# A change to a kernel

A Trainium2 kernel in raw Bass. Each change is traced through the code before it is run; then its result is given, and at the end why.

## The inputs

From the reference program:

~~~python
D_MODEL = 1024
BATCH = 1
SEQ = 512
DEPTH = 1
GRID_W = 64
CTX_LEN = 256
D_MIX = D_MODEL
HEAD_DIM = 64
RW_W = D_MIX // 4
RW_H = RW_W // HEAD_DIM
RW_DH = HEAD_DIM
RW_LW = 64
RW_LA = 64
RW_LG = 128
NA_W = D_MIX // 2
NA_H = NA_W // HEAD_DIM
NA_KR = 8
NA_KC = 16
SC_W = D_MIX - RW_W - NA_W
SC_K = 3
PEER_H = 8
PEER_NKEYS = 128
PEER_N = PEER_NKEYS * PEER_NKEYS
PEER_DQ = 256
PEER_TOPK = 16
PEER_CHUNK = 128
NORM_EPS = 1e-6
GN_EPS = 64e-5
NEG_INF = -1e30
IN_SPLITS = (RW_W, RW_W, RW_W, 2 * RW_LW, 2 * RW_LA, RW_LG, NA_W, NA_W, NA_W, SC_W, SC_W, SC_W)
D_IN = sum(IN_SPLITS)
DEPTH_2 = 2
MEM_LEN = 256
ROPE_THETA = 10000.0
BLOCK = 128
SWA_HEADS = 8
SWA_KV_HEADS = 2
SWA_WINDOW = 128
MLA_HEADS = 8
MLA_Q_RANK = 384
MLA_KV_RANK = 256
MLA_NOPE_DIM = 64
MLA_ROPE_DIM = 32
MLA_V_DIM = 64
A_Q = SWA_HEADS * HEAD_DIM
A_KV = SWA_KV_HEADS * HEAD_DIM
EVEN_IN = A_Q + 2 * A_KV + MLA_Q_RANK + MLA_KV_RANK + MLA_ROPE_DIM
DIL_HEADS = D_MODEL // HEAD_DIM
X_HEADS = 4
def setup_inputs(seed=0):
    out = dict(first_inputs(seed))
    for name, value in second_inputs(seed + 1).items():
        if name != "x":
            out[name + "_2"] = value
    return out
def setup_inputs(seed=0):
    import zlib
    import numpy as np
    out = dict(_drawn_inputs(seed))
    spreads = {}
    factors = {'norm1_g': 6.08,
     'norm2_g': 8.0,
     'rw_w_up': 8.0,
     'rw_a0': 8.0,
     'rw_a_up': 2.726,
     'rw_k_k': 8.0,
     'rw_k_a': 8.0,
     'rw_lnx_g': 8.0,
     'na_rpb': 8.0,
     'l0_mix_norm_2': 8.0,
     'l0_sinks_2': 8.0,
     'l0_q_norm_2': 8.0,
     'l0_kv_norm_2': 8.0,
     'l0_x_norm_2': 8.0,
     'l0_mem_norm_2': 8.0,
     'l0_ffn_norm_2': 6.38,
     'l1_mix_norm_2': 8.0,
     'l1_x_norm_2': 8.0,
     'l1_mem_norm_2': 8.0,
     'l1_ffn_norm_2': 19.692,
     'final_norm_2': 7.886}
    for name, (base, spread) in spreads.items():
        noise = np.random.default_rng([zlib.crc32(name.encode()), seed]).standard_normal(out[name].shape)
        drawn = base * np.exp(spread * noise) if base else spread * noise
        out[name] = jnp.asarray(drawn.astype(out[name].dtype))
    for name, factor in factors.items():
        out[name] = (out[name] * factor).astype(out[name].dtype)
    return out
~~~

## The kernel

This version passes the check below. Parts that the changes do not touch are left out, as marked.

~~~python
from contextlib import ExitStack
import numpy as np
import concourse.bass as bass
from concourse import mybir
F32 = mybir.dt.float32
U32 = mybir.dt.uint32
I32 = mybir.dt.int32
ACT = mybir.ActivationFunctionType
ALU = mybir.AluOpType
AX = mybir.AxisListType.X
P = 128
D = 1024
# ... lines 13 to 26 left out
    def __init__(self, sem, step=1):
        self.sem, self.step, self.value, self.at = sem, step, 0, {}
    def up(self, key):
        self.value += self.step
        assert self.at.setdefault(key, self.value) == self.value, key
        return self.sem, self.step
# ... lines 33 to 40 left out
    def wait_ge(self, signal, key):
        if not self.counting:
            v = signal.at[key]
            if self.met.get(signal, 0) < v:
                self.met[signal] = v
                self.e.wait_ge(signal.sem, v)
    def up(self, signal, key=None):
        self.steps += 1
        self.latest = signal, (self.steps if key is None else key)
        return signal.up(self.latest[1])
    def in_order(self):
        if self.latest:
            self.wait_ge(*self.latest)
    def claim(self, place, signal, key):
        if place in self.over:
            self.wait_ge(*self.over[place])
        self.over[place] = signal, key
# ... lines 58 to 80 left out
def constants():
# ... lines 82 to 102 left out
    c["cols"] = np.stack([np.tile(f64, 4), inv96, np.full(P, 1e-6), np.full(P, 64e-5),
# ... lines 104 to 106 left out
    mult = ((dist >= 0) & (dist <= 128)).astype(int) + ((dist >= 0) & (dist % 4 == 0)) \
# ... lines 108 to 112 left out
    for tile in (0, 1, 3):
        ci = (NA_SPAN * tile + p % NA_SPAN)[:, None]
        cj = NA_FIRST[tile] + np.arange(NA_KEYS)[None, :]
        c0 = np.clip(ci - 8, 0, 48)
# ... lines 117 to 155 left out
    k.bank = [PS[:, 512 * b:512 * b + 512] for b in range(8)]
# ... lines 157 to 162 left out
    k.ident, k.ones, k.headones = k.K["ident"], k.K["ones"], k.K["headones"]
# ... lines 164 to 202 left out
    a.S = [A.take(width) for _ in range(2)]
    a.PT = [A.take(width) for _ in range(2)]
    a.O = [A.take(P) for _ in range(TT)]
    a.small = A.take(4, 8)
# ... lines 207 to 244 left out
    S, na = k.S, k.na
# ... lines 246 to 254 left out
    S, I, na = k.S, k.I, k.na
# ... lines 256 to 261 left out
    for n, (dst, src) in enumerate(k.rows_of):
# ... lines 263 to 283 left out
    S = k.S
# ... lines 285 to 322 left out
    S = k.S
    for tag, dst, n in (("x", k.XT, T), ("ctx", k.HC, TC)):
# ... lines 325 to 350 left out
    S, na = k.S, k.na
    p.e.memset(k.ROWS, 0.0).then_inc(*p.up(S.rows_zeroed, 0))
    for tag, dst, n in (("x", k.XT, T), ("ctx", k.HC, TC)):
# ... lines 354 to 359 left out
    for tag, src, dst, r in (("lat", k.XT, k.HT, k.rstd), ("ctx", k.HC, k.HC, k.rstd_ctx)):
# ... lines 361 to 379 left out
    S, na = k.S, k.na
# ... lines 381 to 385 left out
    S = k.S
# ... lines 387 to 401 left out
    S = k.S
# ... lines 403 to 405 left out
        ins = p.e.matmul(k.bank[7][:, 2 * f:2 * f + 2], k.ada_sum[:, f // 4, f % 4 * P:f % 4 * P + P], k.ones[:, 0:2], start=True,
                         stop=True, skip_group_check=True)
    ins.then_inc(*p.up(S.ada_turned, 1))
def ada_rest_dve(k, p):
    S = k.S
# ... lines 411 to 418 left out
        ins = p.e.matmul(k.bank[b][0:m, 0:n], k.W[slot][:, c, 0:m], rhs(c), start=c == 0, stop=c == c_n - 1,
                         skip_group_check=True)
# ... lines 421 to 423 left out
    for j, (c0, w, n, src) in enumerate(pieces):
# ... lines 425 to 470 left out
    S = k.S
# ... lines 472 to 480 left out
def attention_pe(k, p, a):
    S = k.S
    run(a.prep_pe(k, p, a, 0))
    barrier(k, p, a.name + "<")
    for i in range(a.n):
        work = Work(a.prep_pe(k, p, a, i + 1) if i + 1 < a.n else None)
        units = a.units(i)
        for step, u in attention_order(a):
# ... lines 489 to 501 left out
            tile, c0, w, _, _, va, _ = units[u]
# ... lines 503 to 523 left out
                p.claim(("bank", a.store), (S.act_stored, S.dve_stored)[tile % 2], key)
                p.e.transpose(k.bank[a.store][:, 0:P], a.O[tile], k.ident).then_inc(*p.up(S.store_filled, key))
    barrier(k, p, a.name + ">")
def attention_act(k, p, a):
    S = k.S
    run(a.prep_act(k, p, a, 0))
    barrier(k, p, a.name + "<")
    for i in range(a.n):
        work = Work(a.prep_act(k, p, a, i + 1) if i + 1 < a.n else None)
        units = a.units(i)
        for step, u in attention_order(a):
# ... lines 535 to 548 left out
            if step == "scores":
                s, cols = a.S[u % 2], a.small[:, u % 4, :]
# ... lines 551 to 565 left out
            elif step == "store" and tile % 2 == 0:
# ... lines 567 to 570 left out
def attention_dve(k, p, a):
    S = k.S
# ... lines 573 to 575 left out
    for i in range(a.n):
        work = Work(a.prep_dve(k, p, a, i + 1) if i + 1 < a.n else None)
        units = a.units(i)
        for step, u in attention_order(a):
# ... lines 580 to 594 left out
            tile, c0, w, _, _, _, bias = units[u]
            cols = a.small[:, u % 4, :]
# ... lines 597 to 626 left out
            elif step == "store" and tile % 2 == 1:
# ... lines 628 to 633 left out
    a.scores, a.weights, a.out, a.store = (0, 1), (2, 3), 4, 5
def two_heads(a, units):
    a.units = units
# ... lines 637 to 640 left out
        ins = p.e.matmul(k.bank[b][0:m, 0:n], k.W[slot][:, c, 0:m], rhs(c), start=c == 0, stop=c == c_n - 1,
                         skip_group_check=True)
# ... lines 643 to 652 left out
        ins = p.e.transpose(k.bank[b][:, j * P:j * P + P], v_f[:, j * P:j * P + P], k.ident)
# ... lines 654 to 658 left out
def rotary_act(k, p, m, raw, b, scale, key, former=None, n=T):
# ... lines 660 to 664 left out
def rotary_pe(k, p, m, rot, raw, b, key, n=T):
# ... lines 666 to 669 left out
def rotary_dve(k, p, m, raw, parts, cos, sin, b, key, n=T):
# ... lines 671 to 676 left out
    S, na = k.S, k.na
# ... lines 678 to 686 left out
    S, na = k.S, k.na
# ... lines 688 to 711 left out
    S = k.S
# ... lines 713 to 727 left out
    S = k.S
    for j, dst in enumerate((a.q_n, a.k_n, a.v_f)):
        for part, (c0, n) in enumerate(((0, T), (T, TC))[:2 if j else 1]):
# ... lines 731 to 753 left out
    S = k.S
    for j in range(3):
        for part, (c0, n) in enumerate(((0, T), (T, TC))[:2 if j else 1]):
# ... lines 757 to 766 left out
    S = k.S
# ... lines 768 to 776 left out
    S = k.S
# ... lines 778 to 792 left out
    a.dst = lambda i, tile: k.OT[:, i + 2, :].rearrange("p (r c) -> p r c", c=GW)[:, :, NA_SPAN * tile:NA_SPAN * tile + NA_SPAN]
# ... lines 794 to 802 left out
    S, rw = k.S, k.rw
# ... lines 804 to 904 left out
    S, rw, I = k.S, k.rw, k.I
# ... lines 906 to 914 left out
    S, rw = k.S, k.rw
# ... lines 916 to 919 left out
        for b, (c0, w) in enumerate(HALVES):
# ... lines 921 to 956 left out
    S, rw, cg = k.S, k.rw, k.cg
# ... lines 958 to 998 left out
    S, rw, cg = k.S, k.rw, k.cg
# ... lines 1000 to 1031 left out
    S, rw = k.S, k.rw
# ... lines 1033 to 1046 left out
    S = k.S
# ... lines 1048 to 1098 left out
def chunk_pe(k, p, c):
    S, rw = k.S, k.rw
    B, nk, x = rw.sets[c % 2], 2 if c >= 4 else 1, c // 2 % 2
    KR = B.KR[x]
    def products(step, name, left, right, signal, w=64):
# ... lines 1104 to 1112 left out
    def values(a, s):
# ... lines 1114 to 1146 left out
    S, rw = k.S, k.rw
# ... lines 1148 to 1160 left out
    S, rw = k.S, k.rw
# ... lines 1162 to 1180 left out
    S, rw = k.S, k.rw
# ... lines 1182 to 1189 left out
    S, rw = k.S, k.rw
# ... lines 1191 to 1202 left out
    for step, name, dst in ((3, "Bt", B.Bt), (4, "Kt", B.Kt), (5, "Vt", B.Vt)):
# ... lines 1204 to 1214 left out
    S, rw = k.S, k.rw
# ... lines 1216 to 1233 left out
    for step, name, mask, dst, rows in ((1, "M1", "m_bk", B.NT, B.M1R), (2, "M2", "m_kk", B.M2, B.M2R)):
# ... lines 1235 to 1255 left out
    S, rw = k.S, k.rw
    B, latent = rw.sets[c % 2], c >= 4
    def level(l, dst, signal, key=None):
# ... lines 1259 to 1289 left out
    S, rw = k.S, k.rw
# ... lines 1291 to 1301 left out
        ins = p.e.matmul(corner(k, slot, a, s), KR[HEAD[a], s, 0, :], S0[HEAD[a], s, :], start=False, stop=True,
                         skip_group_check=True)
# ... lines 1304 to 1310 left out
        ins = p.e.matmul(corner(k, slot, a, s), B.Tb[HEAD[a], s, :], rw.RH[HEAD[a], s, :], start=True, stop=True,
                         skip_group_check=True)
# ... lines 1313 to 1320 left out
        ins = p.e.matmul(corner(k, slot, a, s), B.Bt[HEAD[a], s, :], rw.U[HEAD[a], s, :], start=False, stop=True,
                         skip_group_check=True)
    ins.then_inc(*p.up(S.state_filled, (c, "sum" if c >= 4 else "last")))
def outputs_pe(k, p, c):
    S, rw = k.S, k.rw
# ... lines 1326 to 1336 left out
        ins = p.e.matmul(corner(k, slot, a, s), rw.U[HEAD[a], s, :], B.M1R[HEAD[a], s, :], start=False, stop=True,
                         skip_group_check=True)
# ... lines 1339 to 1341 left out
    S, rw = k.S, k.rw
# ... lines 1343 to 1363 left out
    S, rw = k.S, k.rw
# ... lines 1365 to 1376 left out
        both = [part(k, p, c), part(k, p, c + 1)]
# ... lines 1378 to 1390 left out
    S, rw = k.S, k.rw
# ... lines 1392 to 1394 left out
        ins = p.e.matmul(k.bank[4 + h][:, TH * g:TH * g + TH], k.headones, rw.YT[:, g, half(h)], start=True, stop=True,
                         skip_group_check=True)
    ins.then_inc(*p.up(S.head_filled, ("mean", h)))
def heads_spread_pe(k, p, h):
    S, rw = k.S, k.rw
# ... lines 1400 to 1404 left out
    S, rw = k.S, k.rw
# ... lines 1406 to 1413 left out
    S, rw, cg = k.S, k.rw, k.cg
# ... lines 1415 to 1444 left out
def first_out_pe(k, p):
    S = k.S
    rest = range(2, DC)
# ... lines 1448 to 1458 left out
    S = k.S
# ... lines 1460 to 1471 left out
    S = k.S
# ... lines 1473 to 1479 left out
    S = k.S
# ... lines 1481 to 1484 left out
    S = k.S
# ... lines 1486 to 1488 left out
        ins = p.e.matmul(k.bank[7][:, 0:TH], k.ones, k.HT[:, c, half(h)], start=c == 0, stop=c == DC - 1, skip_group_check=True)
    ins.then_inc(*p.up(S.norm_filled, ("norm2", h)))
def norm2_root_act(k, p, h):
    S = k.S
# ... lines 1493 to 1495 left out
def norm2_shift_act(k, p, h):
    S = k.S
    for c in range(DC):
        x = k.HT[:, c, half(h)]
        p.wait_ge(S.normed, (("norm2", h), c))
        p.e.activation(x, x, ACT.Identity, bias=k.mod[:, 24 + c, 0:1]).then_inc(*p.up(S.act_scaled, (("norm2", h), c)))
def norm2_inverse_dve(k, p, h):
    S = k.S
    r = k.rstd[:, half(h)]
    p.wait_ge(S.norm_root, ("norm2", h))
    p.e.reciprocal(r, r).then_inc(*p.up(S.vector_step))
def norm2_scale_dve(k, p, h):
    S = k.S
# ... lines 1509 to 1512 left out
def rows_pe(k, p, h):
    S = k.S
    p.wait_ge(S.act_scaled, (("norm2", h), DC - 1))
# ... lines 1516 to 1522 left out
def rows_act(k, p, h):
    S = k.S
    for t in range(2):
        for part in range(2):
            key = "peer", 2 * h + t, part
            p.wait_ge(S.transposes_filled, key)
            p.e.activation(k.peer.H2[:, 2 * h + t, T * part:T * part + T], k.bank[2 * t + part], ACT.Copy).then_inc(
# ... lines 1530 to 1621 left out
    S = k.S
# ... lines 1623 to 1650 left out
def scores_pe(k, p, q):
    S, e = k.S, k.peer
    h, t0, t1 = CHOICES[q]
    ws, ks, _, _ = choice_buffers(k, q)
    cols = slice(t0 * P, t1 * P)
    def query(j, cs):
# ... lines 1657 to 1659 left out
        for c in cs:
            if q == 0 and j == 0:
                p.wait_ge(S.act_scaled, (("norm2", 0), c))
# ... lines 1663 to 1665 left out
    def keys(j):
        p.wait_ge(S.landed(f"w{2 + j}"), ("keys", q, j))
        p.claim(("bank", 6), S.subkeys_ready, (q, j))
        p.e.transpose(k.bank[6][:, 0:P], ks[j], k.ident).then_inc(*p.up(S.keys_turned, (q, j)))
    def scores(j):
# ... lines 1671 to 1685 left out
def scores_act(k, p, q):
    S, e = k.S, k.peer
    h, t0, t1 = CHOICES[q]
    cols = slice(t0 * P, t1 * P)
    for j in range(2):
# ... lines 1691 to 1693 left out
        p.e.activation(e.Q[:, j, cols], k.bank[4][:, cols], ACT.Copy).then_inc(*p.up(S.query_ready, (q, j)))
        p.wait_ge(S.keys_turned, (q, j))
        p.e.activation(e.KTr[:, j, :], k.bank[6][:, 0:P], ACT.Copy).then_inc(*p.up(S.subkeys_ready, (q, j)))
# ... lines 1697 to 1700 left out
        p.e.activation(flat(e.SC[j])[:, cols], k.bank[5][:, cols], ACT.Copy).then_inc(*p.up(S.key_scores, (q, j)))
# ... lines 1702 to 1712 left out
    for key, ts in [((0, t), slice(t, t + 1)) for t in range(2)] if q == 0 else [(q, slice(*CHOICES[q][1:]))]:
# ... lines 1714 to 1752 left out
    S = k.S
# ... lines 1754 to 1782 left out
def chosen_dve(k, p, q, t0, t1, key, costs):
    S, e = k.S, k.peer
    h, n, ts = CHOICES[q][0], t1 - t0, slice(t0, t1)
    _, _, CA, EQ = choice_buffers(k, q)
    p.in_order()
    p.e.tensor_copy(e.I1f[:, :, ts], e.I1[:, :, ts]).then_inc(*p.up(S.vector_step))
    for t in range(t0, t1):
        p.in_order()
        p.e.tensor_tensor(CA[:, t, :].rearrange("p (i j) -> p i j", j=16), e.V1[:, 0, t, :, None].to_broadcast([P, 16, 16]),
                          e.V1[:, 1, t, None, :].to_broadcast([P, 16, 16]), ALU.add).then_inc(*p.up(S.vector_step))
# ... lines 1793 to 1795 left out
    for j in range(2):
# ... lines 1797 to 1802 left out
        p.e.tensor_tensor(e4, e.PF[:, ts, :, None].to_broadcast([P, n, 16, 16]),
                          e.iota[:, None, None, :].to_broadcast([P, n, 16, 16]), ALU.is_equal).then_inc(*p.up(S.vector_step))
        yield next(costs)
        p.in_order()
        p.e.tensor_tensor(e4, e4, e.I1f[:, j, ts, None, :].to_broadcast([P, n, 16, 16]), ALU.mult).then_inc(*p.up(S.vector_step))
        p.in_order()
        p.e.tensor_reduce(e.SEL[:, j, ts], e4, AX, ALU.add).then_inc(*p.up(S.vector_step))
        yield next(costs)
    p.in_order()
    p.e.scalar_tensor_tensor(out=e.SEL[:, 0, ts], in0=e.SEL[:, 0, ts], scalar=128.0, in1=e.SEL[:, 1, ts], op0=ALU.mult,
                             op1=ALU.add).then_inc(*p.up(S.vector_step))
    p.in_order()
    p.e.tensor_copy(e.IDX[h][:, ts], e.SEL[:, 0, ts]).then_inc(*p.up(S.experts_chosen, key))
    p.e.tensor_tensor(e.E[:, ts], e.TS[:, ts], e.TS[:, ts, 0:1].to_broadcast([P, n, 16]), ALU.subtract).then_inc(
# ... lines 1817 to 1819 left out
    p.e.tensor_reduce(e.SUM[:, ts], e.E[:, ts], AX, ALU.add).then_inc(*p.up(S.vector_step))
    p.in_order()
    p.e.reciprocal(e.SUM[:, ts], e.SUM[:, ts]).then_inc(*p.up(S.vector_step))
    p.in_order()
    p.e.tensor_tensor(e.G[h][:, ts], e.E[:, ts], e.SUM[:, ts, None].to_broadcast([P, n, 16]), ALU.mult).then_inc(*p.up(S.vector_step))
# ... lines 1825 to 1840 left out
    S, e = k.S, k.peer
    tables = {"u": k.I["peer_u"][0], "v": k.I["peer_v"][0]}
    for slot, key in gathers():
# ... lines 1844 to 1847 left out
        elif j in on_pe(t):
# ... lines 1849 to 1892 left out
    S, e = k.S, k.peer
# ... lines 1894 to 1905 left out
                        p.claim(("bank", b), S.tile_added, (t, half))
# ... lines 1907 to 1911 left out
def peer_act(k, p):
    S, e = k.S, k.peer
    old, x = {}, 0
    first_scores_act(k, p)
    for n, combine, dots, between in peer_steps(k, p, window_act, beside_act, second_act):
        for j in range(KN):
            if combine and j in on_pe(combine[1]):
# ... lines 1919 to 1923 left out
                p.e.activation(e.diag[x % 4], k.ident, ACT.Copy, scale=e.AV[:, (n - 1) % 2, j:j + 1]).then_inc(
# ... lines 1925 to 1931 left out
def peer_dve(k, p):
    S, e = k.S, k.peer
# ... lines 1934 to 1936 left out
    for n, combine, dots, between in peer_steps(k, p, window_dve, beside_dve, second_dve):
        for j in range(KN):
            if combine and j not in on_pe(combine[1]):
# ... lines 1940 to 1945 left out
                else:
                    p.e.scalar_tensor_tensor(out=e.ACC[t], in0=e.ring[slot], scalar=factor, in1=e.ACC[t], op0=ALU.mult,
                                             op1=ALU.add).then_inc(*p.up(S.rows_added, (h, t, j)))
                if t >= 2 and dots:
                    between(0.5)
            if dots:
# ... lines 1952 to 1960 left out
                p.e.tensor_tensor_reduce(out=e.prod, in0=e.ring[slot], in1=e.H2[:, t, :], scale=1.0, scalar=0.0, op0=ALU.mult,
                                         op1=ALU.add, accum_out=e.AV[:, n % 2, j:j + 1]).then_inc(
# ... lines 1963 to 1970 left out
        if combine and combine[0] == HEADS - 1 and on_pe(combine[1]):
            h, t = combine
            p.wait_ge(S.rows_combined, (h, t, on_pe(t)[-1]))
            for half in range(2):
                part = e.ACC[t][:, half * T:half * T + T]
                p.in_order()
                p.e.tensor_tensor(part, k.bank[half if t != 1 else 2 + half], part, ALU.add).then_inc(
# ... lines 1978 to 1980 left out
def second_memory(k, A):
# ... lines 1982 to 1991 left out
    k.weights = A.t[:, k.w_at:k.w_at + 8 * D]
# ... lines 1993 to 2003 left out
    small = A.take(4, 8)
# ... lines 2005 to 2008 left out
        a.small, a.raw, a.r = small, raw, r
        a.sum, a.sq, a.late = k.SUMSQ, k.rstd, h == 1
# ... lines 2011 to 2030 left out
        a.O = [k.K["headones"], k.K["flip"]]
# ... lines 2032 to 2044 left out
def beside_sp(k, p, h):
    S = k.S
    if h in (0, 1):
# ... lines 2048 to 2052 left out
        p.e.dma_start(k.angles[0].bitcast(I32), k.I["positions_2"].to_broadcast([P, T])).then_inc(
            *p.up(S.landed("positions"), h))
    if h == 0:
        for name in ("causal", "dilated", "window"):
            p.e.dma_start(k.K[name], k.C[name]).then_inc(*p.up(S.landed("masks"), name))
        p.e.dma_start(k.sinks, k.I["l0_sinks_2"].rearrange("(a n) -> a n", a=1).to_broadcast([P, 8])).then_inc(
# ... lines 2059 to 2120 left out
def beside_act(k, p, h):
# ... lines 2122 to 2129 left out
    if h in (1, 2):
        for half in range(2):
# ... lines 2132 to 2134 left out
            p.e.activation(k.MT[:, 4 * half:4 * half + 4, P * (h - 1):P * h], k.bank[7].rearrange("p (a b) -> p a b", b=P),
                           ACT.Copy).then_inc(*p.up(S.mem_turned, (h - 1, half)))
# ... lines 2137 to 2143 left out
    if h in (4, 6):
        l = (h - 4) // 2
        for i in range(4):
# ... lines 2147 to 2149 left out
            if i < 2:
                p.e.activation(k.mem_k[l][:, 2 * i:2 * i + 2, :], pairs(k.bank[7]), ACT.Copy).then_inc(*p.up(S.mem_ready, (l, i)))
            else:
                p.e.activation(k.mem_v[l][:, :, TC * (i - 2):TC * (i - 1)], pairs(k.bank[7]), ACT.Copy).then_inc(
                    *p.up(S.mem_ready, (l, i)))
            yield
def beside_dve(k, p, h):
    S = k.S
    if h in (0, 1):
# ... lines 2159 to 2167 left out
        p.e.tensor_scalar(ang, ang, k.K["cols"][:, h:h + 1], None, ALU.mult).then_inc(*p.up(S.vector_step))
# ... lines 2169 to 2172 left out
        for shift in (12582912.0, -12582912.0):
            p.in_order()
            p.e.tensor_scalar(n, n, shift, None, ALU.add).then_inc(*p.up(S.vector_step))
            yield
        for c in TURNS:
            p.in_order()
            p.e.scalar_tensor_tensor(out=ang, in0=n, scalar=-c, in1=ang, op0=ALU.mult, op1=ALU.add).then_inc(*p.up(S.vector_step))
            yield
        p.in_order()
        p.e.tensor_scalar(n, ang, float(np.pi / 2), None, ALU.add).then_inc(*p.up(S.vector_step))
# ... lines 2183 to 2187 left out
        p.e.tensor_tensor(n, n, pos, ALU.add).then_inc(*p.up(S.vector_step))
# ... lines 2189 to 2197 left out
    if h == 3:
# ... lines 2199 to 2201 left out
        p.e.reciprocal(k.mem_r, k.mem_r).then_inc(*p.up(S.vector_step))
# ... lines 2203 to 2213 left out
def occupied(k, p, a, n, b):
    if a.h_id == 0:
        return
    if ("bank", b) in p.over:
        p.wait_ge(*p.over["bank", b])
    for _ in range(n):
        p.e.matmul(k.bank[b][:, 0:P], k.ident, k.ident, start=True, stop=True, skip_group_check=True)
def load_wide(k, p, key, pieces, over=None):
# ... lines 2222 to 2224 left out
    for j, (dst, src) in enumerate(pieces(k.wide[d])):
        p.e.dma_start(dst, src).then_inc(*p.up(k.S.landed(f"wide{d}"), (key, j)))
# ... lines 2227 to 2251 left out
def late_dve(k, p, a, key, bank):
    p.in_order()
    p.wait_ge(k.S.proj_filled, key)
    p.e.tensor_tensor(pairs(bank), pairs(bank), a.r[:, 0, :][:, None, :].to_broadcast([P, 2, TH]), ALU.mult).then_inc(
# ... lines 2256 to 2260 left out
def square_act(k, p, a, tag, i, norm=None, gain=None):
    S = k.S
    p.wait_ge(S.residual_added, (tag, i))
    if a.late and norm is not None:
        for c in (2 * i, 2 * i + 1):
            p.e.activation(a.u[:, c, :], a.X[:, c, :], ACT.Copy, scale=k.cg[gain][:, c:c + 1]).then_inc(*p.up(S.act_scaled, (norm, c)))
    p.e.activation(pairs(squares_of(a, i, tag)), a.X[:, 2 * i:2 * i + 2, :], ACT.Square).then_inc(*p.up(S.residual_squared, (tag, i)))
def sum_dve(k, p, a, tag, i):
# ... lines 2269 to 2271 left out
    p.e.tensor_tensor(a.sum, a.sum, squares_of(a, i), ALU.add).then_inc(*p.up(S.residual_summed, (tag, i)))
def add_dve(k, p, a, tag, i, bank):
# ... lines 2274 to 2276 left out
    p.e.tensor_tensor(x, pairs(bank), x, ALU.add).then_inc(*p.up(k.S.residual_added, (tag, i)))
# ... lines 2278 to 2312 left out
def scale_dve(k, p, a, tag, dst, gain, then=None, needed=True):
# ... lines 2314 to 2317 left out
    p.e.reciprocal(a.r[:, 0, :], a.r[:, 0, :]).then_inc(*p.up(S.vector_step))
# ... lines 2319 to 2332 left out
def out_pe(k, p, a, tag, stores, chunks=DC):
    S = k.S
    def block(c):
        for stored in stores[c]:
            p.wait_ge(*stored)
# ... lines 2338 to 2379 left out
def experts_dve(k, p, a, tag):
    S = k.S
    for i in range(4):
# ... lines 2383 to 2386 left out
        for x in range(2):
            c = 2 * i + x
            p.in_order()
            p.e.scalar_tensor_tensor(out=a.X[:, c, :], in0=k.bank[4 + i][:, TH * x:TH * x + TH], scalar=k.gate2[:, c:c + 1],
                                     in1=a.X[:, c, :], op0=ALU.mult, op1=ALU.add).then_inc(
# ... lines 2392 to 2395 left out
        self.bias, self.sink, self.ready, self.values_at, self.ends, self.dst = bias, sink, ready, values_at, ends, dst
        self.block, self.mark = block, mark
        self.m = sum(x.shape[1] for x in keys)
        self.nb = 0 if bias is None else bias.shape[1]
class Fill:
    def __init__(self, steps):
        self.steps, self.marks, self.held = steps, set(), None
    def take(self, n, unit):
        while n:
            if self.held is not None and self.held > unit:
                return
            self.held, x = None, next(self.steps, None)
            if x is None:
                return
            if isinstance(x, int):
                n -= 1
                yield x
            elif x[0] == "after":
                self.held = x[1]
            else:
                self.marks.add(x)
    def until(self, mark, unit):
        while mark is not None and mark not in self.marks:
            assert self.held is None or self.held <= unit
# ... lines 2420 to 2426 stand in the diff
    for u in range(n):
        waiting, ended = ended, []
        paired = both_halves(units, u + 1)
        if u + 1 < n and not paired:
            yield "scores", u + 1
        for x in waiting:
            yield "store", x
        yield "fill", u
        if paired:
            yield "scores", u + 1
        yield "weights", u
        if u:
            yield "output", u - 1
            if units[u - 1].ends:
                ended.append(u - 1)
        yield "pause", u
    yield "rest", 0
    for x in ended:
        yield "store", x
    yield "output", n - 1
    yield "store", n - 1
def stores_of(k, a, name, units):
    out = {}
    for u, x in enumerate(units):
        if x.ends:
            out.setdefault(x.block, []).append((stored_by(k, a, x.tile), (name, u)))
    return out
# ... lines 2454 to 2462 stand in the diff
    return (u + 1 < len(units) and units[u].c0 == 0 and units[u + 1].c0 == 64 and units[u].q.shape[0] == 64
            and units[u + 1].q.shape[0] == 64)
def unit_scores_pe(k, p, name, units, group):
    S = k.S
    for u in group:
        x = units[u]
        for ready in x.ready:
            p.wait_ge(*ready)
        if x.nb < x.m:
            p.claim(("bank", 2 + u % 2), S.weights_exp, (name, u))
        else:
            p.claim(("bank", 2 + u % 2), S.scores_low if x.sink is None else S.scores_biased, (name, u))
    for j in range(len(units[group[0]].keys)):
        for u in group:
            x, c0 = units[u], sum(y.shape[1] for y in units[u].keys[:j])
            ins = p.e.matmul(k.bank[2 + u % 2][:, c0:c0 + x.keys[j].shape[1]], x.q, x.keys[j], start=True, stop=True,
                             skip_group_check=True)
            if j == len(x.keys) - 1:
# ... lines 2481 to 2487 stand in the diff
            for n in fill.take(rate, min(u + 1, len(units) - 1)):
                filled += n
                yield n
        elif step == "rest":
            yield from fill.rest()
        elif step == "pause":
            yield unit_cost(x)
        elif step == "scores":
            yield from fill.until(x.mark, u - 1)
            if u in made:
                continue
            group = (u, u + 1) if both_halves(units, u) else (u,)
            made.update(group)
            unit_scores_pe(k, p, name, units, group)
        elif step == "weights":
            if filled < 4 * MM:
                occupied(k, p, a, 1, 4)
            p.wait_ge(S.weights_exp, key)
            p.claim(("bank", 4), weights_by(k, a, u), key)
            for j in range(x.m // P):
                ins = p.e.transpose(k.bank[4][:, j * P:j * P + P], a.S[u % 2][:, j * P:j * P + P], k.ident)
            ins.then_inc(*p.up(S.weights_filled, key))
        elif step == "output":
            if filled < 4 * MM:
# ... lines 2512 to 2529 stand in the diff
        if step == "fill":
            yield from fill.take(rate, min(u + 1, len(units) - 1))
        elif step == "rest":
            yield from fill.rest()
        elif step == "pause":
            yield unit_cost(x)
        elif step == "scores":
            yield from fill.until(x.mark, u - 1)
            s, bank = a.S[u % 2], k.bank[2 + u % 2]
            if x.nb < x.m and u >= 2:
                p.wait_ge(S.weights_filled, (name, u - 2))
            p.wait_ge(S.scores_low, key)
            if x.nb:
                last = x.nb == x.m and x.sink is None
                p.e.activation(s[:, 0:x.nb], s[:, 0:x.nb], ACT.Exp, bias=low, scale=-1.0, accum_out=cols[:, 2:3]).then_inc(
                    *(p.up(S.weights_exp, key) if last else p.up(S.scalar_step)))
            if x.nb < x.m:
                c = 3 if x.nb else 2
                p.e.activation(s[:, x.nb:x.m], bank[:, x.nb:x.m], ACT.Exp, bias=low, scale=-1.0,
                               accum_out=cols[:, c:c + 1]).then_inc(*p.up(S.weights_exp, key))
            if x.sink is not None:
                p.e.activation(cols[:, 3:4], x.sink, ACT.Exp, bias=low, scale=-1.0).then_inc(*p.up(S.weights_exp, key))
        elif step == "weights" and weights_by(k, a, u) is S.act_weights:
            if u >= 2:
# ... lines 2554 to 2560 stand in the diff
            p.wait_ge(S.output_filled, key)
            p.e.activation(a.O[x.tile][:, x.c0:x.c0 + x.w], k.bank[5][:, 0:x.w], ACT.Copy, scale=cols[:, 4:5]).then_inc(
# ... lines 2563 to 2574 stand in the diff
        if step == "fill":
            yield from fill.take(rate, min(u + 1, len(units) - 1))
        elif step == "rest":
            yield from fill.rest()
        elif step == "pause":
            yield unit_cost(x)
        elif step == "scores":
            yield from fill.until(x.mark, u - 1)
            s, bank = a.S[u % 2], k.bank[2 + u % 2]
            if x.nb and u >= 2:
                p.wait_ge(S.weights_filled, (name, u - 2))
            p.in_order()
            p.wait_ge(S.scores_filled, key)
            if x.nb:
                last = x.nb == x.m and x.sink is None
                p.e.tensor_tensor_reduce(out=s[:, 0:x.nb], in0=bank[:, 0:x.nb], in1=x.bias, scale=1.0, scalar=FAR, op0=ALU.add,
                                         op1=ALU.min, accum_out=low).then_inc(*p.up(S.scores_low if last else S.scores_biased, key))
            if x.nb < x.m:
                c = 1 if x.nb else 0
                p.e.tensor_reduce(cols[:, c:c + 1], bank[:, x.nb:x.m], AX, ALU.min).then_inc(
                    *(p.up(S.vector_step) if x.nb else p.up(S.scores_low, key)))
                if x.nb:
                    p.in_order()
                    p.e.tensor_tensor(low, low, cols[:, 1:2], ALU.min).then_inc(*p.up(S.scores_low, key))
# ... lines 2599 to 2629 stand in the diff
    p.e.activation(a.raw[0:rows, j, 0:n], src, ACT.Copy, **({} if scale is None else dict(scale=scale))).then_inc(
        *p.up(k.S.raw_ready, key))
def rotate_pe(k, p, a, j, out, rot, key, rows=P):
    n = out.shape[1]
    if key[0] == "in":
        occupied(k, p, a, 2, 1)
    p.wait_ge(k.S.raw_ready, key)
    p.e.matmul(out, rot[0:rows, 0:rows], a.raw[0:rows, j, 0:n], start=True, stop=True, skip_group_check=True).then_inc(
        *p.up(k.S.rotation_filled, key))
def rotate_dve(k, p, a, j, out, dst, cos, sin, key, rows=P):
    n = out.shape[1] // TH
    p.in_order()
    p.wait_ge(k.S.raw_ready, key)
    c, s = (x[0:rows, None, :].to_broadcast([rows, n, TH]) for x in (cos, sin))
    p.e.tensor_tensor(dst, pairs(a.raw[0:rows, j, 0:n * TH]), c, ALU.mult).then_inc(*p.up(k.S.vector_step))
    p.wait_ge(k.S.rotation_filled, key)
    p.e.tensor_tensor(pairs(out), pairs(out), s, ALU.mult).then_inc(*p.up(k.S.vector_step))
    p.in_order()
    p.e.tensor_tensor(dst, dst, pairs(out), ALU.add).then_inc(*p.up(k.S.rotated, key))
def inputs_sp(k, p, a):
    w, h = k.I["l0_w_in_2"], a.h_id
    for j in range(2):
        load_wide(k, p, ("in", h, f"q{j}"), by_columns(w, 256 * j, 256))
    def twice(slot):
        to = slot.rearrange("p (c n) -> p c n", n=256)
# ... lines 2655 to 2702 left out
def inputs_act(k, p, a):
# ... lines 2704 to 2713 left out
    p.e.activation(k.swa_v[:, 2 * h:2 * h + 2, :], k.bank[5][:, 0:TH].rearrange("p (a b) -> p a b", b=P),
                   ACT.Copy).then_inc(*p.up(S.values_ready, ("swa", h)))
# ... lines 2716 to 2722 left out
    p.e.activation(a.CQ[:, 0:2, :], pairs(k.bank[6]), ACT.Copy).then_inc(*p.up(S.act_emptied, ("in", h, "cq01")))
# ... lines 2724 to 2731 left out
    p.e.activation(k.CKV[:, 1, TH * h:TH * h + TH], k.bank[5][:, 0:TH], ACT.Copy).then_inc(*p.up(S.scalar_step))
# ... lines 2733 to 2823 left out
def latent_act(k, p, a):
# ... lines 2825 to 2832 left out
    for t in range(2 * h + 2):
        yield 4 * MM
        p.wait_ge(S.proj_filled, ("latent_v", h, t))
        p.e.activation(a.mla_v[:, t, :], k.bank[6], ACT.Copy).then_inc(*p.up(S.act_emptied, ("latent_v", h, t)))
    for i in range(4):
# ... lines 2838 to 2845 left out
        for j in range(2):
# ... lines 2847 to 2853 left out
            if h:
                p.e.activation(a.mla_k[i % 2][0:64, j, :], k.bank[j][0:64], ACT.Copy).then_inc(
                    *p.up(S.act_emptied, ("latent_k", h, i, j)))
            elif j:
                p.e.activation(a.mla_k[i % 2][0:64], pairs(k.bank[0][0:64]), ACT.Copy).then_inc(
# ... lines 2859 to 2862 left out
def latent_dve(k, p, a):
# ... lines 2864 to 2868 left out
    p.e.reciprocal(a.r, a.r).then_inc(*p.up(S.vector_step))
# ... lines 2870 to 2932 left out
def cross_act(k, p, a, l):
    S, h = k.S, a.h_id
    for j in range(2):
        for x in range(2):
            yield from product_pause(DC)
        p.wait_ge(S.dve_scaled if a.late else S.proj_filled, ("xq", l, h, j))
        p.e.activation(a.q[:, 2 * j:2 * j + 2, :], pairs(k.bank[6 + j]), ACT.Copy, scale=-float(P ** -0.5)).then_inc(
# ... lines 2940 to 2951 left out
def xo_block_pe(k, p, a, l, c, w):
    S, tag = k.S, ("xo", l, a.h_id)
    for t in range(2):
        p.wait_ge(stored_by(k, a, t), (("cross", l, a.h_id), 2 * c + t))
# ... lines 2956 to 3035 left out
def ffn_act(k, p, a, l):
    S, h = k.S, a.h_id
    tag = "ffn", l, h
    for i in range(NH // 2 + 1):
        if i < NH // 2:
# ... lines 3041 to 3044 left out
            p.wait_ge(S.dve_scaled if a.late and i == 0 else S.proj_filled, ("gate", l, h, i))
# ... lines 3046 to 3111 left out
def dilated_act(k, p, a):
    S, h = k.S, a.h_id
    for i in range(4):
# ... lines 3115 to 3125 left out
        p.e.activation(a.dil_v[:, :, 256 * i:256 * i + 256], pairs(k.bank[1]), ACT.Copy).then_inc(*p.up(S.values_ready, ("dil", h, i)))
# ... lines 3127 to 3148 left out
def dilated_units(k, a):
    h, out = a.h_id, []
    for x in range(8):
        i = x // 2
        for t in range(2):
            qt = 2 * h + t
            for g in range(2):
                rows = slice(64 * g, 64 * g + 64)
                keys = [a.dil_k[rows, x, 0:P * t + P]]
                values = [a.dil_v[:, j, P * x + 64 * g:P * x + 64 * g + 64] for j in range(t + 1)]
                if h:
                    first = k.half[0]
                    keys = [first.dil_k[rows, x, :]] + keys
                    values = [first.dil_v[:, j, P * x + 64 * g:P * x + 64 * g + 64] for j in range(2)] + values
# ... lines 3163 to 3185 left out
def result_act(k, p, a):
    h = a.h_id
    for t in range(2):
        p.wait_ge(k.S.transposes_filled, ("out", h, t, 0))
        p.e.activation(a.rows_out[:, t, 0:T], k.bank[result_bank(h, t, 0)], ACT.Copy).then_inc(*p.up(k.S.act_transposed, ("out", h, t)))
# ... lines 3191 to 3200 left out
def out_inverse_dve(k, p, a, j):
    p.wait_ge(k.S.norm_root, ("out_norm", a.h_id))
    p.in_order()
    p.e.reciprocal(a.r[:, j, :], a.r[:, j, :]).then_inc(*p.up(k.S.vector_step))
# ... lines 3205 to 3424 left out
~~~

## The check

Each version is built for the chip and then run in the instruction-level simulator with its race detector on. The run must end, and the outputs must be finite and agree with the reference within bounds. A version can fail by a data race, a semaphore race, a deadlock, NaN or inf, wrong values, a read of memory that it has not written, or a refusal by the build. The simulator fills memory that was never written with NaN and refuses most reads of bytes that still belong to an earlier tile.

## Change 1, to the kernel above

~~~diff
--- before.py
+++ after.py
@@ -2420,7 +2420,30 @@
             yield from self.take(1, unit)
     def rest(self):
         yield from self.take(10**6, 10**6)
-def unit_order(units):
+def late_order(units):
+    n, former = len(units), None
+    yield "scores", 0
+    for u in range(n):
+        paired = both_halves(units, u + 1)
+        if u + 1 < n and not paired:
+            yield "scores", u + 1
+        yield "fill", u
+        if paired:
+            yield "scores", u + 1
+        yield "weights", u
+        if units[u].c0 == 0 and former is not None:
+            yield "outputs", former
+        if units[u].ends:
+            former = u
+        yield "pause", u
+    yield "rest", 0
+    yield "outputs", former
+def group_of(units, u):
+    return (u,) if units[u].w == P else (u - 1, u)
+def unit_order(units, late):
+    if late:
+        yield from late_order(units)
+        return
     n = len(units)
     yield "scores", 0
     ended = []
@@ -2454,9 +2477,7 @@
 def weights_by(k, a, u):
     return k.S.act_weights if a.h_id == 0 or u % 2 == 0 else k.S.dve_weights
 def stored_by(k, a, tile):
-    return k.S.act_stored if a.h_id == 0 or tile == 0 else k.S.dve_stored
-def scaled_by(k, a):
-    return k.S.act_scaled if a.h_id == 0 else k.S.output_scaled
+    return k.S.act_stored if a.h_id == 0 else k.S.dve_stored
 def unit_cost(unit):
     return unit.m * 5 + 300
 def both_halves(units, u):
@@ -2481,7 +2502,7 @@
                 ins.then_inc(*p.up(S.scores_filled, (name, u)))
 def units_pe(k, p, a, name, units, fill, rate):
     S, filled, made = k.S, 0, set()
-    for step, u in unit_order(units):
+    for step, u in unit_order(units, a.late):
         x, key = units[u], (name, u)
         if step == "fill":
             filled = 0
@@ -2512,18 +2533,39 @@
                 occupied(k, p, a, 1, 5)
             p.wait_ge(weights_by(k, a, u), key)
             p.wait_ge(*x.values_at)
-            p.claim(("bank", 5), scaled_by(k, a), key)
+            p.claim(("bank", 5), S.act_scaled, key)
             for j, values in enumerate(x.values):
                 ins = p.e.matmul(k.bank[5][:, 0:x.w], a.PT[u % 2][:, j * P:j * P + P], values, start=j == 0,
                                  stop=j == len(x.values) - 1, skip_group_check=True)
             ins.then_inc(*p.up(S.output_filled, key))
+        elif step == "outputs":
+            if filled < 4 * MM:
+                occupied(k, p, a, 1, 5)
+            p.wait_ge(S.vector_step, ("inverted", *key))
+            p.wait_ge(*x.values_at)
+            p.claim(("bank", 5), S.dve_stored, key)
+            group = group_of(units, u)
+            for v in group:
+                y = units[v]
+                ins = p.e.matmul(k.bank[5][y.c0:y.c0 + y.w, P:2 * P], a.small[:, v % 4, 4:5].to_broadcast([P, y.w]), k.ident,
+                                 start=True, stop=True, skip_group_check=True)
+            ins.then_inc(*p.up(S.store_filled, key))
+            for v in group:
+                p.wait_ge(weights_by(k, a, v), (name, v))
+            for j in range(len(x.values)):
+                for v in group:
+                    y = units[v]
+                    ins = p.e.matmul(k.bank[5][y.c0:y.c0 + y.w, 0:P], y.values[j], a.PT[v % 2][:, j * P:j * P + P], start=j == 0,
+                                     stop=j == len(x.values) - 1, skip_group_check=True)
+                    if j == len(x.values) - 1:
+                        ins.then_inc(*p.up(S.output_filled, (name, v)))
         elif step == "store":
-            p.wait_ge(scaled_by(k, a), key)
+            p.wait_ge(S.act_scaled, key)
             p.claim(("bank", 4), stored_by(k, a, x.tile), key)
             p.e.transpose(k.bank[4][:, 0:P], a.O[x.tile], k.ident).then_inc(*p.up(S.store_filled, key))
 def units_act(k, p, a, name, units, fill, rate):
     S, stored = k.S, {}
-    for step, u in unit_order(units):
+    for step, u in unit_order(units, a.late):
         x, key = units[u], (name, u)
         cols = a.small[:, u % 4, :]
         low = cols[:, 0:1]
@@ -2554,7 +2596,7 @@
                 p.wait_ge(S.output_filled, (name, u - 2))
             p.wait_ge(S.weights_filled, key)
             p.e.activation(a.PT[u % 2][:, 0:x.m], k.bank[4][:, 0:x.m], ACT.Copy).then_inc(*p.up(S.act_weights, key))
-        elif step == "output" and a.h_id == 0:
+        elif step == "output":
             if x.c0 == 0 and x.tile in stored:
                 p.wait_ge(S.store_filled, stored[x.tile])
             p.wait_ge(S.vector_step, ("inverted", *key))
@@ -2563,12 +2605,18 @@
                 *p.up(S.act_scaled, key))
             if x.ends:
                 stored[x.tile] = key
-        elif step == "store" and stored_by(k, a, x.tile) is S.act_stored:
+        elif step == "outputs":
+            if x.tile in stored:
+                p.wait_ge(S.dve_stored, stored[x.tile])
+            p.wait_ge(S.store_filled, key)
+            p.e.activation(a.O[x.tile], k.bank[5][:, P:2 * P], ACT.Copy).then_inc(*p.up(S.act_scaled, key))
+            stored[x.tile] = key
+        elif step == "store":
             p.wait_ge(S.store_filled, key)
             p.e.activation(x.dst, k.bank[4][:, 0:P], ACT.Copy).then_inc(*p.up(S.act_stored, key))
 def units_dve(k, p, a, name, units, fill, rate):
-    S, stored = k.S, {}
-    for step, u in unit_order(units):
+    S = k.S
+    for step, u in unit_order(units, a.late):
         x, key = units[u], (name, u)
         cols = a.small[:, u % 4, :]
         low = cols[:, 0:1]
@@ -2599,31 +2647,27 @@
             if x.sink is not None:
                 p.in_order()
                 p.e.tensor_tensor(low, low, x.sink, ALU.min).then_inc(*p.up(S.scores_low, key))
-        elif step == "weights" and weights_by(k, a, u) is S.dve_weights:
-            if u >= 2:
-                p.wait_ge(S.output_filled, (name, u - 2))
-            p.wait_ge(S.weights_filled, key)
-            p.e.tensor_copy(a.PT[1][:, 0:x.m], k.bank[4][:, 0:x.m]).then_inc(*p.up(S.dve_weights, key))
+        elif step == "weights" and a.late:
+            if weights_by(k, a, u) is S.dve_weights:
+                if u >= 2:
+                    p.wait_ge(S.output_filled, (name, u - 2))
+                p.wait_ge(S.weights_filled, key)
+                p.e.tensor_copy(a.PT[1][:, 0:x.m], k.bank[4][:, 0:x.m]).then_inc(*p.up(S.dve_weights, key))
+            p.wait_ge(S.weights_exp, key)
+            if x.sink is not None or 0 < x.nb < x.m:
+                p.e.tensor_tensor(cols[:, 2:3], cols[:, 2:3], cols[:, 3:4], ALU.add).then_inc(*p.up(S.vector_step))
+                p.in_order()
+            p.e.reciprocal(cols[:, 4:5], cols[:, 2:3]).then_inc(*p.up(S.vector_step, ("inverted", *key)))
+        elif step == "outputs":
+            p.wait_ge(S.output_filled, key)
+            p.wait_ge(S.act_scaled, key)
+            p.e.tensor_tensor(x.dst, k.bank[5][:, 0:P], a.O[x.tile], ALU.mult).then_inc(*p.up(S.dve_stored, key))
         elif step == "output":
             p.wait_ge(S.weights_exp, key)
             if x.sink is not None or 0 < x.nb < x.m:
                 p.e.tensor_tensor(cols[:, 2:3], cols[:, 2:3], cols[:, 3:4], ALU.add).then_inc(*p.up(S.vector_step))
             p.in_order()
-            if a.h_id == 0:
-                p.e.reciprocal(cols[:, 4:5], cols[:, 2:3]).then_inc(*p.up(S.vector_step, ("inverted", *key)))
-                continue
-            p.e.reciprocal(cols[:, 4:5], cols[:, 2:3]).then_inc(*p.up(S.vector_step))
-            p.in_order()
-            if x.c0 == 0 and x.tile in stored:
-                p.wait_ge(S.store_filled, stored[x.tile])
-            p.wait_ge(S.output_filled, key)
-            p.e.tensor_scalar(a.O[x.tile][:, x.c0:x.c0 + x.w], k.bank[5][:, 0:x.w], cols[:, 4:5], None,
-                              ALU.mult).then_inc(*p.up(S.output_scaled, key))
-            if x.ends:
-                stored[x.tile] = key
-        elif step == "store" and stored_by(k, a, x.tile) is S.dve_stored:
-            p.wait_ge(S.store_filled, key)
-            p.e.tensor_copy(x.dst, k.bank[4][:, 0:P]).then_inc(*p.up(S.dve_stored, key))
+            p.e.reciprocal(cols[:, 4:5], cols[:, 2:3]).then_inc(*p.up(S.vector_step, ("inverted", *key)))
 def rotate_act(k, p, a, j, src, scale, key, rows=P, made=None):
     n = src.shape[1]
     p.wait_ge(made or k.S.proj_filled, key)
~~~

### Trace

1. The diff, hunk by hunk.
- Hunk 1 adds `late_order` (steps scores, fill, weights, outputs, pause, rest), `group_of`, and the `late` argument; `a.late` is `h == 1`.
- Hunk 2 makes `stored_by` return `dve_stored` for every tile of half 1 and removes `scaled_by`.
- Hunk 3 passes `a.late` in `units_pe`.
- Hunk 4 adds the PE step "outputs": bank 5 columns 128:256 take a broadcast of `a.small[:, v % 4, 4:5]`, columns 0:128 take values times `a.PT[v % 2]`; semaphores `store_filled`, `output_filled`, `dve_stored`, `vector_step`.
- Hunks 5 and 6 add the ACT step "outputs": bank 5 columns 128:256 are copied to `a.O[x.tile]`, raising `act_scaled`.
- Hunk 7 moves the DVE reciprocal into "weights" for the late half and adds the DVE "outputs" multiply into `x.dst`; the `output_scaled` and DVE "store" blocks go.

2. Unit shapes. In `dilated_units` the loop `for g in range(2)` with `rows = slice(64 * g, 64 * g + 64)` gives two units per tile, with values 64 columns wide. `both_halves` tests `c0 == 0` followed by `c0 == 64`, and the old code wrote `a.O[x.tile][:, x.c0:x.c0 + x.w]`. So even units carry c0 = 0, and odd units carry c0 = 64 and end the tile. The constructor line for the unit is left out. `group_of(units, 1)` is (0, 1) when w is 64.

3. `late_order` by hand for these pairs.
- Start: scores 0, which makes group (0, 1) on PE.
- u = 0: `both_halves(units, 1)` is false; scores 1, fill 0, weights 0; `former` is None; pause.
- u = 1: paired; fill 1, scores 2, weights 1; c0 is 64, so no outputs; `former = 1`.
- u = 2: scores 3, fill 2, weights 2, then "outputs" 1.
- u = 3: fill, scores 4, weights 3; `former = 3`.
- u = 4: weights 4, then "outputs" 3. After the last unit: rest, then "outputs" n − 1.
In every case weights u comes before the outputs step that consumes unit u − 2. For full-width units (w = P, each with c0 = 0 and ending) the order is weights u, then outputs u − 1.

4. `a.PT[0]` at u = 2. `weights_by` gives `act_weights` for even u, so ACT writes `a.PT[0]` in weights 2, after `p.wait_ge(S.output_filled, (name, u - 2))`, which is key (name, 0). PE raises that key only in "outputs" 1, on the last matmul for v = 0. In ACT's stream weights 2 stands before ACT's own "outputs" 1. Does PE's "outputs" 1 need anything from ACT that comes after weights 2?

5. PE's "outputs" 1, wait by wait.
- `occupied(k, p, a, 1, 5)` waits on the former claim of bank 5, made earlier.
- `("inverted", name, 1)`: DVE raises it in weights 1. Before that DVE runs scores 2 (needs `scores_filled` 2 and `weights_filled` 0) and waits on `weights_exp` 1, all earlier work.
- `claim(("bank", 5), S.dve_stored, key)` waits on the former claim only.
- `weights_by(k, a, v)` for v = 0, 1: ACT weights 0 and DVE weights 1, both earlier.
PE does not wait on `act_scaled` (name, 1) or on `act_weights` (name, 2) here. PE's weights 2 before it needs `weights_exp` 2 (ACT scores 2) and the bank 4 claim `dve_weights` 1. No cycle forms at u = 2; ACT blocks in weights 2 until PE finishes the v = 0 products.

6. Next pair. PE weights 3 claims bank 4 on `act_weights` 2, released after step 5. PE scores 4 claims banks 2 and 3 on signals of units 2 and 3; DVE scores 3 precedes DVE weights 2, and ACT scores 3 precedes ACT weights 2. PE "outputs" 3 waits on `dve_stored` (name, 1), which DVE raises after `output_filled` 1 and `act_scaled` 1, both reachable. DVE weights 3 waits on `output_filled` (name, 1), already raised. The chain advances.

7. Bank 5 during "outputs" 1. PE raises `store_filled` after the two broadcast matmuls into `k.bank[5][..., P:2 * P]` and goes straight on to the value matmuls into `k.bank[5][y.c0:y.c0 + y.w, 0:P]`, waiting only on `weights_by`. ACT reads `k.bank[5][:, P:2 * P]` on all 128 partitions after `p.wait_ge(S.store_filled, key)`. Is that read ordered against the value matmuls? The Trainium skill, PSUM page, states that two engines on one bank and quadrant collide even on disjoint columns, so an order is needed.

8. Paired units. ACT weights 2 waits on `output_filled` (name, 0), raised on the last v = 0 matmul. The last v = 1 matmul, into partitions 64:128, is issued after it and raises (name, 1). ACT then copies bank 4 and reads bank 5, partitions 64:128 included. ACT's waits on the way are `weights_filled` 2 (raised before "outputs" 1), `store_filled` 1, and no `dve_stored` on the first visit of the tile. None covers the last v = 1 matmul, so that write and the ACT read are unordered in bank 5, quadrants 2 and 3. For the final "outputs" n − 1 ACT has no wait on `output_filled` n − 2 either, so every value matmul of the group is unordered with the read.

9. Full-width units (the cross attention, `2 * c + t` in `xo_block_pe`). At u = 1, DVE handles weights 1; ACT's "outputs" 0 waits only on `store_filled` 0, while PE continues into columns 0:128 of the same partitions. The same unordered pair appears.

10. Remaining places.
- DVE's multiply waits on `output_filled` key (the last matmul, and the Trainium skill, TensorE page, states matmuls complete in program order) and on `act_scaled`, so its bank 5 read is apart from both PE and ACT; one PSUM input is legal.
- `start=j == 0` for v = 0 and v = 1 touch quadrants 0–1 and 2–3, so neither clears the other's bits.
- The new DVE reciprocal lacks an `in_order` without the add, but `weights_exp` follows DVE's `low` write through `scores_low`. Column 4 of slot u % 4 is read by PE in the outputs of unit u's group and rewritten at u + 4; for odd u DVE has waited on `act_scaled` of that group by then, and for u = 0 the rewrite at weights 4 follows DVE "outputs" 1.
- The stationary operand with a zero column step: the Trainium skill does not say it is refused; a refusal by the build stays possible.
- `a.O[x.tile]` is rewritten by ACT after `dve_stored` `stored[x.tile]` within one call.

11. Weighing. No deadlock follows from steps 4 to 6. The fault certain on every schedule is the missing order between ACT's read of bank 5 columns 128:256 and PE's value matmuls into the same bank and quadrants. A build refusal of the broadcast operand would come earlier but is not supported by a printed rule. The forecast is a PSUM bank conflict reported as a data race.

Verdict before the run: it fails with a data race (chance of passing: 22 in 100).

### Result

The version failed with a data race.

~~~text
PsumBankConflict: PSUM bank conflict (core 0): Activation READ(banks) and the earlier PE WRITE(banks) both use PSUM bank 5, partitions 64-95, and nothing orders them: the earlier instruction is PE instruction #6778 and engine Activation is only synchronized with PE instructions through #6777.
Prior Instruction I-9509 :  PE Matmult out=[dt.float32@banks_set+264704:[[4096, 64], [1, 128]]] in=[dt.float32@arena_set+37406:[[52992, 128], [1, 128]], dt.float32@arena_set+44230:[[52992, 128], [1, 64]]] start_tensor_calc=False stop_tensor_calc=True tile_size=(128, 64) tile_position=(0, 64)  update:S[output_filled]++1
Current Instruction I-14780 : ACT Activation wait:S[store_filled]>=65 out=[dt.float32@arena_set+8448:[[52992, 128], [1, 128]]] in=[dt.float32@banks_set+2688:[[4096, 128], [1, 128]], 0, 1, 0] func=ActivationFunctionType.Copy  update:S[act_scaled]++1
~~~

## Trying a fix

Step 8 found this: PE #6778, at tile_position (0, 64) with start False and stop True, is the last v = 1 product. ACT is synchronized through #6777, the v = 0 product; store_filled>=65 does not cover #6778. ACT must wait for output_filled of key.

~~~diff
--- before.py
+++ after.py
@@ -2609,5 +2609,5 @@
             if x.tile in stored:
                 p.wait_ge(S.dve_stored, stored[x.tile])
-            p.wait_ge(S.store_filled, key)
+            p.wait_ge(S.output_filled, key)
             p.e.activation(a.O[x.tile], k.bank[5][:, P:2 * P], ACT.Copy).then_inc(*p.up(S.act_scaled, key))
             stored[x.tile] = key
~~~

The key's `output_filled` comes from the group's last matmul, so both broadcasts and all value products precede ACT's read, for paired and full-width units alike. PE needs only earlier ACT work to reach it, so no cycle forms. The next write of bank 5 waits for `dve_stored`, which follows `act_scaled`. Left-out readers of the stored tiles, or wrong values behind the race, remain possible, but a pass is likelier. Chance of passing: 82 in 100.

The patched version passed the check.

The pass confirms that the patched version ends without a race and with values within bounds; it was not run on a chip. The patch cures the fault and keeps the change. It gives up only the overlap that was the fault, of ACT's copy to `a.O[x.tile]` with value products of the group that ACT had not yet waited for. In the "outputs" step PE still raises `store_filled`, for which no printed line of that step now waits.

## Why change 1 failed

The rule, from the PSUM page as step 7 has it, goes by bank and quadrant, so disjoint columns need an order too. Before the change half 1's bank 5 was read by DVE in "output", after `p.wait_ge(S.output_filled, key)`; ACT did the same for half 0. On a chip (not run) an overlap would, by that page, raise `PSUM_COLLISION` and can return wrong data to the reader.

The trace in hindsight. Step 8 decided it. One sentence of step 3 is false: weights u comes before the outputs step that consumes unit u − 2 for even u of paired units. For odd u from 3 on it comes after ("outputs" 1 precedes weights 3, as step 6 uses), and with full-width units "outputs" u − 2 precedes weights u. The verdict does not rest on that sentence. In step 1, hunk 6 alone adds ACT's "outputs"; hunk 5 only drops the test `a.h_id == 0` from ACT's "output".

Step 2 inferred c0 and `ends` with the constructor line left out; `tile_position=(0, 64)` and `tile_size=(128, 64)` agree with it. The doubt in step 10 about the broadcast operand is settled for the build: the failing and the patched version with it both built, which says nothing about the chip. The conflict of step 9 and the final-group case were not reported; the patched version orders both, since ACT's "outputs" step waits for the group's `output_filled`.

To carry over. When two engines use one PSUM bank, check that any two of their accesses to the same bank and quadrant are ordered, one way or the other, whichever columns they touch. Where matmul results share a bank and another engine reads one of them, each PE write to that bank in a quadrant that the read touches must either be covered by the reader's wait or be held until the read is done, including such writes of the second member of a pair.
